# A change to a kernel

A Trainium2 kernel in raw Bass. Each change is traced through the code before it is run; then its result is given, and at the end why.

## The inputs

From the reference program:

~~~python
D_MODEL = 2048
BATCH = 1
SEQ = 512
DEPTH = 1
DEC_BATCH = 1
DEC_SEQ = 32
PAST_LEN = 128
CHUNK = 64
Q_BLOCK = 128
EPS = 1e-6
NEG_INF = -1e30
N_MOD = 6
MLA_HEADS = 8
QK_NOPE = 128
QK_ROPE = 64
V_HEAD = 128
KV_LORA = 512
ROPE_THETA = 10000.0
FOX_HEADS = 8
FOX_HEAD_DIM = 128
FORGET_BIAS_INIT = 2.0
PEER_HEADS = 8
N_KEYS = 128
N_EXPERTS = N_KEYS * N_KEYS
PEER_QDIM = 256
PEER_TOPK = 16
PEER_BLOCK = 128
MLA_Q_COLS = MLA_HEADS * (QK_NOPE + QK_ROPE)
FOX_COLS = FOX_HEADS * FOX_HEAD_DIM
SPLIT_0 = MLA_Q_COLS
SPLIT_1 = SPLIT_0 + KV_LORA
SPLIT_2 = SPLIT_1 + QK_ROPE
SPLIT_3 = SPLIT_2 + 3 * FOX_COLS
SPLIT_4 = SPLIT_3 + FOX_HEADS
SPLIT_5 = SPLIT_4 + D_MODEL
IN_COLS = SPLIT_5 + D_MODEL
kernel_name = "mla_fox_peer_streaming_encoder_step"
_drawn_inputs = setup_inputs
def setup_inputs(seed: int = 0) -> dict:
    key = jax.random.key(seed)
    ks = jax.random.split(key, 32)
    nrm = lambda k, shape, sc: jax.random.normal(k, shape, jnp.float32) * sc
    d = D_MODEL
    return {
        'x_prompt': nrm(ks[0], (BATCH, SEQ, d), 1.0),
        'x_sample': nrm(ks[1], (DEC_BATCH, DEC_SEQ, d), 1.0),
        'c_prompt': nrm(ks[2], (BATCH, d), 1.0),
        'c_sample': nrm(ks[3], (DEC_BATCH, d), 1.0),
        'cache_mla_latent': nrm(ks[4], (DEPTH, DEC_BATCH, PAST_LEN, KV_LORA), 1.0),
        'cache_mla_krope': nrm(ks[5], (DEPTH, DEC_BATCH, PAST_LEN, QK_ROPE), 1.0),
        'cache_fox_k': nrm(ks[6], (DEPTH, DEC_BATCH, PAST_LEN, FOX_HEADS, FOX_HEAD_DIM), 1.0),
        'cache_fox_v': nrm(ks[7], (DEPTH, DEC_BATCH, PAST_LEN, FOX_HEADS, FOX_HEAD_DIM), 1.0),
        'cache_fox_logf': jax.nn.log_sigmoid(nrm(ks[8], (DEPTH, DEC_BATCH, PAST_LEN, FOX_HEADS), 1.0) + FORGET_BIAS_INIT),
        'w_ada': nrm(ks[9], (DEPTH, d, N_MOD * d), 0.5 * d ** -0.5),
        'b_ada': nrm(ks[10], (DEPTH, N_MOD * d), 0.02),
        'norm1_g': 1.0 + nrm(ks[11], (DEPTH, d), 0.02),
        'w_in': nrm(ks[12], (DEPTH, d, IN_COLS), d ** -0.5),
        'fox_fbias': FORGET_BIAS_INIT + nrm(ks[13], (DEPTH, FOX_HEADS), 0.5),
        'kv_norm_g': 1.0 + nrm(ks[14], (DEPTH, KV_LORA), 0.02),
        'w_ukv': nrm(ks[15], (DEPTH, KV_LORA, MLA_HEADS * (QK_NOPE + V_HEAD)), KV_LORA ** -0.5),
        'w_o_mla': nrm(ks[16], (DEPTH, MLA_HEADS * V_HEAD, d), (MLA_HEADS * V_HEAD) ** -0.5),
        'w_o_fox': nrm(ks[17], (DEPTH, FOX_COLS, d), FOX_COLS ** -0.5),
        'w_out': nrm(ks[18], (DEPTH, d, d), d ** -0.5),
        'norm2_g': 1.0 + nrm(ks[19], (DEPTH, d), 0.02),
        'peer_wq': nrm(ks[20], (DEPTH, d, PEER_HEADS * PEER_QDIM), d ** -0.5),
        'peer_keys1': nrm(ks[21], (DEPTH, N_KEYS, PEER_QDIM // 2), (PEER_QDIM // 2) ** -0.5),
        'peer_keys2': nrm(ks[22], (DEPTH, N_KEYS, PEER_QDIM // 2), (PEER_QDIM // 2) ** -0.5),
        'peer_u': nrm(ks[23], (DEPTH, N_EXPERTS, d), d ** -0.5),
        'peer_v': nrm(ks[24], (DEPTH, N_EXPERTS, d), 1.0),
        'final_g': 1.0 + nrm(ks[25], (d,), 0.02),
    }
def setup_inputs(seed=0):
    import zlib
    import numpy as np
    out = dict(_drawn_inputs(seed))
    spreads = {}
    factors = {'cache_mla_krope': 2.912,
     'cache_fox_logf': 20.399,
     'norm1_g': 2.987,
     'kv_norm_g': 2.995,
     'final_g': 7.396,
     'norm2_g': 2.872}
    for name, (base, spread) in spreads.items():
        noise = np.random.default_rng([zlib.crc32(name.encode()), seed]).standard_normal(out[name].shape)
        drawn = base * np.exp(spread * noise) if base else spread * noise
        out[name] = __import__('jax').numpy.asarray(drawn.astype(out[name].dtype))
    for name, factor in factors.items():
        out[name] = (out[name] * factor).astype(out[name].dtype)
    return out
~~~

## The kernel

This version passes the check below. Parts that the changes do not touch are left out, as marked.

~~~python
import numpy as np
import concourse.bass as bass
from concourse import mybir
from contextlib import ExitStack
D, TP, TS, PAST = 2048, 512, 32, 128
T = TP + TS
P = 128
KC = D // P
NH, HD, ROPE, LORA = 8, 128, 64, 512
NKEY = T + PAST
QT = TP // P
NT = QT + 1
HALF = T // 2
# ... lines 14 to 19 left out
PH, NK, TOPK = 8, 128, 16
SLOTS = PH * TOPK
RING = 4
FB = 8
GR = 4
N_MOD = 6 * KC
ADA_A = 2 * KC
# ... lines 27 to 37 left out
DN = 3
TD = DN * P
NB = B_UT + NK * NK // P
S_AT = [(2, 0), (3, 0), (2, 128), (4, 0), (3, 256)]
S_W = [128 * (t + 1) for t in range(QT)] + [TS + PAST]
P_AT = [0, 128, 384, 768, 1280]
P_W = P_AT[-1] + S_W[-1]
# ... lines 45 to 47 left out
def rows(t):
    return P if t < QT else TS
# ... lines 50 to 57 left out
def build(nc, wstream, x_t, c_t, c_rows, b_ada, g1, g2, kvg, final_g, fbias, lat_cache, kr_cache, kf_cache, vf_cache,
          logf_cache, keys, peer_u, peer_v, aug_ones, consts, outs):
    F32, U32 = mybir.dt.float32, mybir.dt.uint32
    ACT, ALU, AX = mybir.ActivationFunctionType, mybir.AluOpType, mybir.AxisListType
# ... lines 62 to 66 left out
    with ExitStack() as ctx:
        def sb(name, shape, dt=F32):
            return ctx.enter_context(nc.sbuf_tensor(name, shape, dt))
        def sem(name):
            return ctx.enter_context(nc.semaphore(name))
        ring = sb("ring", [P, RING, D])
        hreg = sb("hreg", [P, KC, T])
        oreg = sb("oreg", [P, KC, T])
# ... lines 75 to 84 left out
        def area(name, w, p=P):
            return arena[0:p, offs[name]:offs[name] + w]
        v_tok = area("v", CW_A).rearrange("p (t c) -> p t c", t=6)
        lat_tok = arena[:, 0:NT * LORA].rearrange("p (t c) -> p t c", t=NT)
        latT = area("latT", 4 * NKEY).rearrange("p (k t) -> p k t", k=4)
# ... lines 90 to 98 left out
        prob = area("prob", P_W)
# ... lines 100 to 130 left out
        late = sb("late", [P, 2 * D])
        crow = late.rearrange("p (g n) -> p g n", g=2)
        fgb = late[:, 0:D]
        krT = sb("krT", [ROPE, NKEY])
# ... lines 135 to 137 left out
        kvgb = sb("kvgb", [P, LORA])
        keyT = sb("keyT", [P, 2, NK])
        cT = sb("cT", [P, KC, 2])
        bad = sb("bad", [P, N_MOD])
        g1T = sb("g1T", [P, KC])
        g2T = sb("g2T", [P, KC])
        mod = sb("mod", [P, N_MOD, 2])
        cf = sb("cf", [P, KC, 2])
        rstd = sb("rstd", [P, T])
        stat = sb("stat", [P, 4, NT])
# ... lines 148 to 153 stand in the diff
        idx8 = sb("idx8", [P, 4, GR], U32)
        got = sb("got", [P, 2, GR])
        stage = sb("stage", [P, 2, TD])
# ... lines 157 to 159 left out
        NS = TP * SLOTS // P + TS * SLOTS // P
        SL = NT * SLOTS
        experts = late[:, D:D + SL].bitcast(U32)
        at_dot = late[:, D + SL:D + 2 * SL].bitcast(U32)
        gates = late[:, D + 2 * SL:D + 3 * SL]
        gsum = sb("gsum", [P, NT * PH])
        wts = sb("wts", [P, NS])
        pb = [ctx.enter_context(nc.psum_tensor(f"pb{i}", [P, 512], F32)) for i in range(8)]
        w_in = [sem(f"w_in{r}") for r in range(RING)]
        w_used = [sem(f"w_used{r}") for r in range(RING)]
        small_in = sem("small_in")
# ... lines 171 to 177 stand in the diff
        out_s = sem("out_s")
        sq_ok, ssq_ok, var_ok, rstd_ok = sem("sq_ok"), sem("ssq_ok"), sem("var_ok"), sem("rstd_ok")
        silu_ok = sem("silu_ok")
        ada_ok, row_ok, col_ps, col_ok = sem("ada_ok"), sem("row_ok"), sem("col_ps"), sem("col_ok")
        cf_ok, hn_ok, h_ok, h_half = sem("cf_ok"), sem("hn_ok"), sem("h_ok"), sem("h_half")
        tokm = sem("tokm")
        tokm_ev = sem("tokm_ev")
        lat_ss, lat_rs, lat_ok = sem("lat_ss"), sem("lat_rs"), sem("lat_ok")
# ... lines 186 to 192 stand in the diff
        rope_in, rope_ok = sem("rope_in"), sem("rope_ok")
        krt_ps, krt_ok = sem("krt_ps"), sem("krt_ok")
        s_ok, mx_ok, exp_ok, prob_ok = sem("s_ok"), sem("mx_ok"), sem("exp_ok"), sem("prob_ok")
# ... lines 196 to 200 left out
        q_ok, sc_ps, sc_ok = sem("q_ok"), sem("sc_ps"), sem("sc_ok")
# ... lines 202 to 213 left out
        ht_ps, ht_ok = sem("ht_ps"), sem("ht_ok")
# ... lines 215 to 218 left out
        block = ctx.enter_context(nc.Block())
        UB_MLA = 2
        UB_FOX = UB_MLA + 6 * NH
        UB_OUT = UB_FOX + 4 * NH
# ... lines 223 to 232 stand in the diff
            with sp.Fori(0, NB // RING) as i:
                for r in range(RING):
                    sp.wait_ge(w_used[r], i + 1)
                    sp.dma_start(ring[:, r, :], wstream[i * RING + r]).then_inc(w_in[r], 16)
            for b in range(NB // RING * RING, NB):
                sp.wait_ge(w_used[b % RING], b // RING + 1)
                sp.dma_start(ring[:, b % RING, :], wstream[b]).then_inc(w_in[b % RING], 16)
        @block.tensor
        def _(pe):
            def mm(out, lhsT, rhs, start=True, stop=True):
                return nc.tensor.matmul(out, lhsT, rhs, start=start, stop=stop)
            def tr(out, in_):
                p = in_.shape[0]
                return nc.tensor.transpose(out, in_, ident[0:p, 0:p])
            def blk(base, j, i=0, per=4):
                b = base + j
                pe.wait_ge(w_in[b % RING], 16 * (b // RING + 1) + 16 * (per // RING) * i)
                return b % RING
            def used(ins, slot):
                ins.then_inc(w_used[slot], 1)
            def ada_row(base, j, i, ps):
                s = blk(base, j, i)
                for k in range(KC):
                    last = mm(ps, cT[:, k, :], ring[:, s, k * P:(k + 1) * P], k == 0, k == KC - 1)
                last.then_inc(ada_ok, 1)
                pe.drain().then_inc(w_used[s], 1)
            def ada_cols(n, blocks, batch, ps):
                pe.wait_ge(row_ok, blocks)
                pe.wait_ge(col_ok, batch)
                for j in range(n):
                    last = mm(ps[:, 2 * j:2 * j + 2], mrow[:, j, :], ident[0:2, 0:2])
                last.then_inc(col_ps, 1)
            def sumsq():
# ... lines 266 to 276 stand in the diff
                    sumsq()
            def token_major(base, nblk, bank0, tiles, lhs, kper, first):
                for c in range(nblk):
                    s = blk(base, c)
                    for kk in range(kper):
# ... lines 282 to 284 left out
                        for t in tiles:
                            m = rows(t) if t < 5 else P
                            last = mm(pb[bank0 + t][0:m, :], lhs(k, t), ring[:, s, kk * 512:(kk + 1) * 512],
                                      k == 0, k == nblk * kper - 1)
                    used(last, s)
            def h_tile(k, t):
                return hreg[:, k, t * P:t * P + rows(t)]
# ... lines 292 to 308 stand in the diff
                for c in range(4):
                    last = tr(pb[t][:, c * P:c * P + m], lat_tok[0:m, t, c * P:(c + 1) * P])
                last.then_inc(latT_ps, 1)
            pe.wait_ge(logf_ok, 1)
            band = cn["band"]
            pe.wait_ge(rope_in, 2)
# ... lines 315 to 317 left out
            mm(pb[6][0:NH, PAST:PAST + TS], logf[0:TS, 4, :], band[0:TS, 0:TS], False, True).then_inc(cum_ps, 1)
            pe.wait_ge(latT_ok, NT)
            pe.wait_ge(cache_in, 16)
            pe.wait_ge(frow_ok, 1)
# ... lines 322 to 330 left out
            pe.wait_ge(f_z, 1)
            for t in range(NT):
                last = tr(pb[7][0:rows(t), t * ROPE:(t + 1) * ROPE], krT[:, t * P:t * P + rows(t)])
            last.then_inc(krt_ps, 1)
            pe.wait_ge(tokm_ev, 12)
            pe.wait_ge(krt_ok, 1)
            def project(s, lhs, m, src, width, unit0, i, per, ready=False):
                for hf in range(2):
                    u = unit0 + hf
                    pe.wait_ge(proj_free[hf], u // 2 + (per // 2) * i)
                    for k in range(src.shape[1]):
                        if ready and hf == 0:
                            pe.wait_ge(h_ok, KC + k + 1)
                        last = mm(pb[hf][0:m, 0:width], lhs(k), src[:, k, hf * width:(hf + 1) * width],
                                  k == 0, k == src.shape[1] - 1)
                    last.then_inc(proj, 1)
                return last
            def scores_mla(g):
# ... lines 349 to 351 left out
                for t in range(NT):
# ... lines 353 to 356 left out
                    last = mm(pb[b][0:m, c:c + S_W[t]], qr[:, q], krT[:, ks], False, True)
                last.then_inc(s_ok, 1)
            def scores_fox(g, h):
# ... lines 360 to 362 left out
                for t in range(NT):
                    m, (b, c) = rows(t), S_AT[t]
                    q = slice(t * P, t * P + m)
                    if t < QT:
                        mm(pb[b][0:m, c:c + S_W[t]], qn[:, q], kn[:, 0:S_W[t]], True, False)
                        last = mm(pb[b][0:m, c:c + S_W[t]], aug_q[:, q], aug_k[:, 0:S_W[t]], False, True)
                    else:
# ... lines 370 to 372 left out
                        last = mm(pb[b][0:m, c + TS:c + TS + PAST], aug_q[:, q], aug_k[:, T:NKEY], False, True)
                last.then_inc(s_ok, 1)
            def weighted_values(g):
                pe.wait_ge(prob_ok, g + 1)
                pe.wait_ge(o_ok, g + 1)
                def pt(bank, col, kt):
                    for t in range(kt, QT):
                        last = tr(pb[bank][:, col + (t - kt) * P:col + (t - kt + 1) * P],
# ... lines 381 to 398 left out
            def proj_mla(i):
                s = blk(B_MLA, 2, i)
                last = project(s, lambda k: ring[:, s, k * P:(k + 1) * P], P, hreg, HALF, UB_MLA, i, 6)
# ... lines 402 to 423 left out
            def proj_fox(i):
                s = blk(B_FOX, 2, i)
                project(s, lambda k: ring[:, s, k * P:(k + 1) * P], P, hreg, HALF, UB_FOX, i, 4)
                pe.drain().then_inc(w_used[s], 1)
                s2 = blk(B_FOX, 3, i)
                project(s2, lambda k: ring[:, s2, k * P:(k + 1) * P], P, hreg, HALF, UB_FOX + 2, i, 4)
                pe.drain().then_inc(w_used[s2], 1)
            def keys_out(h):
                pe.wait_ge(o_ok, NH + h + 1)
                for t in range(NT):
                    m = rows(t)
                    o = pb[5][0:m, t * P:(t + 1) * P] if t < QT else pb[6][0:m, 0:P]
                    last = tr(o, kn[:, t * P:t * P + m])
                last.then_inc(kt_ps, 1)
# ... lines 438 to 452 left out
            with pe.Fori(0, KC) as i:
                def unit(hf, q, s, off, src, k0, n):
                    for k in range(n):
                        last = mm(pb[4 * hf + q][:, 0:HALF], ring[:, s, off + k * P:off + (k + 1) * P],
# ... lines 457 to 462 left out
                pe.drain().then_inc(w_used[sf], 1)
                so = blk(B_MERGE, 2, i)
                for hf in range(2):
                    unit(hf, 2, so, 0, oreg, 0, NH)
                    unit(hf, 3, so, NH * P, oreg, NH, NH)
                pe.drain().then_inc(w_used[so], 1)
                sm = blk(B_MERGE, 3, i)
                for hf in range(2):
                    unit(hf, 0, sm, 0, hreg, 0, KC).then_inc(mg_ps, 1)
# ... lines 472 to 478 stand in the diff
                    project(s, lambda k: ring[:, s, k * P:(k + 1) * P], P, merged, HALF, UB_OUT + 2 * j, i, 4)
                    pe.drain().then_inc(w_used[s], 1)
            pe.wait_ge(sq_ok, 2)
# ... lines 482 to 484 left out
            pe.wait_ge(small_in, 16 * NSMALL)
            with pe.Fori(0, KC // 4) as i:
                for j in range(4):
                    s = blk(B_WQ, j, i)
                    project(s, lambda k: ring[:, s, k * P:(k + 1) * P], P, hreg, HALF, UB_WQ + 2 * j, i, 8, j == 0)
                    pe.drain().then_inc(w_used[s], 1)
                    pe.wait_ge(q_ok, 4 * i + j + 1)
                    pe.wait_ge(sc_ok, 4 * i + j + 1)
                    for t in range(NT):
                        m = rows(t)
                        o = pb[2][0:m, t * P:(t + 1) * P] if t < QT else pb[3][0:m, 0:P]
                        last = mm(o, qn_peer[:, t * P:t * P + m], keyT[:, j % 2, :])
                    last.then_inc(sc_ps, 1)
            def gate2_rows(g):
                for k in range(KC):
                    c = 4 + k // 4
                    last = mm(pb[c][:, (k % 4) * P:(k % 4 + 1) * P],
                              mod[:, 5 * KC + k, g:g + 1].to_broadcast([P, P]), ident)
                last.then_inc(g2_ps, 1)
            def tokens_of(src, t, m, s):
                for k in range(KC):
                    last = tr(pb[4 + k // 4][0:m, (k % 4) * P:(k % 4 + 1) * P], src[:, k, t * P:t * P + m])
                last.then_inc(s, 1)
            def dense(t0, t1):
                with pe.Fori(t0, t1) as i:
                    for j in range(4):
                        s = blk(B_UT, j, i)
                        pe.wait_ge(a_free[j], i + 1)
                        for k in range(KC):
                            last = mm(pb[j][:, 0:TD], ring[:, s, k * P:(k + 1) * P], hreg[:, k, 0:TD], k == 0, k == KC - 1)
# ... lines 515 to 527 stand in the diff
                pe.wait_ge(acc_free, n)
                if t == QT:
                    gate2_rows(1)
                    pe.wait_ge(g2_ok, 2)
                tokens_of(oreg, t, rows(t), x2t_ps)
            pe.wait_ge(acc_ok, 1)
            for c in range(4):
                last = mm(pb[c][0:TS, :], cn["stack"][:, 0:TS], accs[NT - 1][:, c * 512:(c + 1) * 512])
            last.then_inc(sum_ps, 1)
        @block.scalar
        def _(act):
            def a(out, in_, fn=ACT.Copy, **kw):
# ... lines 540 to 561 stand in the diff
                    for g, cols in enumerate((slice(0, TP), slice(TP, T))):
                        a(hreg[:, k, cols], hreg[:, k, cols], ACT.Identity, scale=cf[:, k, g:g + 1],
                          bias=mod[:, scale0 + k, g:g + 1]).then_inc(*((h_ok, 1) if g else (h_half, 1)))
            def copy_rows(n, blocks, batch, src):
                act.wait_ge(col_ps, batch)
# ... lines 567 to 577 stand in the diff
                a(lat_tok[0:m, t, :], pb[t][0:m, :], ACT.Square, accum_out=stat[0:m, 0, t:t + 1])
            act.drain().then_inc(lat_ss, 1)
            def rope_copy(bank, unit, kf, u):
                act.wait_ge(proj, u)
                act.wait_ge(rope_ok, kf)
                a(rope_x, pb[bank][0:ROPE, 0:HALF])
                a(rope_r[0:32, :], pb[bank][32:64, 0:HALF])
# ... lines 585 to 591 stand in the diff
            act.wait_ge(f_z, 1)
            a(fw[:, 2, :], fw[:, 1, :], ACT.Exp, scale=-1.0)
            act.drain()
            a(fw[:, 3, :], fw[:, 2, :], ACT.Ln, bias=1.0)
            act.drain().then_inc(f_l, 1)
            for t in range(NT):
                act.wait_ge(latT_ps, t + 1)
                m = rows(t)
                a(latT[:, :, t * P:t * P + m], pb[t][:, :].rearrange("p (c t) -> p c t", c=4)[:, :, 0:m]).then_inc(latT_ok, 1)
# ... lines 601 to 619 left out
            def copy_pt(g):
                act.wait_ge(pt_ps, 3 * g + 1)
                act.wait_ge(pv_ok, g + 1)
                act.wait_ge(aug_st, 64)
# ... lines 624 to 636 left out
            def evict_mla(i):
                act.wait_ge(s_ok, i)
                for hf in range(2):
                    act.wait_ge(proj, UB_MLA + hf + 1 + 6 * i)
                    a(qn[:, hf * HALF:(hf + 1) * HALF], pb[hf][:, 0:HALF]).then_inc(proj_free[hf], 1)
                for hf in range(2):
                    rope_copy(hf, 0, 2 + 2 * i + hf, UB_MLA + 2 + hf + 1 + 6 * i)
                    act.drain().then_inc(proj_free[hf], 1)
                    act.drain().then_inc(rope_in, 1)
# ... lines 646 to 663 left out
            def evict_fox(i):
                act.wait_ge(s_ok, NH + i)
                act.wait_ge(kt_ps, i)
                for hf in range(2):
                    act.wait_ge(proj, UB_FOX + hf + 1 + 4 * i)
                    a(qn[:, hf * HALF:(hf + 1) * HALF], pb[hf][:, 0:HALF], scale=SC_FOX).then_inc(proj_free[hf], 1)
                for hf in range(2):
                    act.wait_ge(proj, UB_FOX + 2 + hf + 1 + 4 * i)
                    a(kn[:, hf * HALF:(hf + 1) * HALF], pb[hf][:, 0:HALF]).then_inc(proj_free[hf], 1)
# ... lines 673 to 693 left out
            with act.Fori(0, KC) as i:
                for hf in range(2):
                    act.wait_ge(mg_ps, 2 * i + hf + 1)
                    act.wait_ge(mg_free[hf], i + 1)
                    a(sg[:, 2 * hf, :], pb[4 * hf][:, 0:HALF], ACT.Sigmoid)
# ... lines 699 to 705 stand in the diff
            with act.Fori(0, KC // 4) as i:
                for j in range(4):
                    n = 4 * i + j
                    for hf in range(2):
                        act.wait_ge(proj, UB_WQ + 2 * j + hf + 1 + 8 * i)
                        a(qn_peer[:, hf * HALF:(hf + 1) * HALF], pb[hf][:, 0:HALF]).then_inc(proj_free[hf], 1)
# ... lines 712 to 716 left out
                    act.drain().then_inc(sc_ok, 1)
            def dense_out(i, first=False):
                for j in range(4):
                    act.wait_ge(a_ps, 4 * i + j + 1)
                    if not first or j >= 2:
                        act.wait_ge(a_st[j % 2], 32 * i + 16 * (j // 2))
                    a(stage[:, j % 2, :], pb[j][:, 0:TD]).then_inc(a_free[j], 1)
                    act.wait_ge(a_free[j], i + 2)
                    act.dma_start(dots_dram[bass.ds(P * (4 * i + j), P), :], stage[:, j % 2, :]).then_inc(a_st[j % 2], 16)
            def to_sbuf(dst, banks, m):
                for c in range(4):
                    a(dst[0:m, c * 512:(c + 1) * 512], pb[banks + c][0:m, :])
# ... lines 729 to 745 stand in the diff
                dense_out(i)
            def gelu(n, c0, w):
                act.wait_ge(dot_ok, n + 1)
                a(wts[:, c0:c0 + w], wts[:, c0:c0 + w], ACT.Gelu).then_inc(gelu_ok, 1)
            gelu(0, (QT - 1) * SLOTS, SLOTS)
            gelu(1, QT * SLOTS, TS)
            with act.Fori(D1, NK // 4) as i:
                dense_out(i)
            def dots_in(c):
                with act.Fori(c * CH // FB, (c + 1) * CH // FB) as i:
                    for lap in range(2):
                        act.wait_ge(ss_in[lap], 16 * GR * (i + 1))
                        a(wts[:, bass.ds(FB * i + GR * lap, GR)], got[:, lap, :]).then_inc(ss_free[lap], 1)
                act.drain().then_inc(dot_ok, 1)
                gelu(2 + c, c * CH, CH)
            def finish(n, t):
# ... lines 762 to 766 left out
                a(stat[0:m, 1, t:t + 1], stat[0:m, 1, t:t + 1], ACT.Sqrt).then_inc(y_rs2, 1)
                act.wait_ge(y_ok, n + 1)
                dst = y_p[0, t * P:(t + 1) * P, :] if t < QT else y_s[0, :, :]
# ... lines 770 to 777 stand in the diff
                    act.wait_ge(y_ok, NT - 1)
                    to_sbuf(g2b, 4, P)
                    act.drain().then_inc(g2_ok, 1)
# ... lines 781 to 783 left out
        @block.vector
        def _(dve):
            v = nc.vector
            def mod_out(n, batch, idx, ps):
                dve.wait_ge(col_ps, batch + 2)
                v.tensor_tensor(mod[:, bass.ds(idx, n), :], ps.rearrange("p (n g) -> p n g", g=2),
                                bad[:, bass.ds(idx, n)].rearrange("p (n o) -> p n o", o=1).to_broadcast([P, n, 2]),
                                ALU.add).then_inc(col_ok, 1)
            def mod_blocks(base, js, i, idx):
                for q, j in enumerate(js):
                    b = base + j
                    sl = b % RING
                    dve.wait_ge(w_in[sl], 16 * (b // RING + 1) + 16 * i)
# ... lines 797 to 801 left out
                    v.tensor_tensor_reduce(out=ring[:, sl, :], in0=ring[:, sl, :], in1=crow[:, 1, :], scale=1.0, scalar=0.0,
                                           op0=ALU.mult, op1=ALU.add, accum_out=msum[:, q, 1:2]).then_inc(w_used[sl], 1)
                dve.drain()
                n = len(js)
                v.reduce_sum(msum[:, 0:n, 0:1].rearrange("p n o -> p (n o)"), part[:, 0:n, :], AX.X)
                dve.drain()
# ... lines 808 to 845 stand in the diff
            v.reciprocal(stat[:, 1, :], stat[:, 1, :])
            dve.drain().then_inc(lat_rs, 1)
            def rotate(dst, hf, n):
                dve.wait_ge(rope_in, n)
                cols = slice(hf * HALF, (hf + 1) * HALF)
                v.tensor_tensor(rope_x, rope_x, cn["cos"][0:ROPE, cols], ALU.mult)
                v.tensor_tensor(rope_r, rope_r, cn["sin"][0:ROPE, cols], ALU.mult)
# ... lines 853 to 857 left out
            dve.wait_ge(f_ps, 1)
# ... lines 859 to 866 left out
            dve.drain().then_inc(f_z, 1)
            dve.wait_ge(lat_rs, 2)
            for t in range(NT):
                m = rows(t)
                v.scalar_tensor_tensor(lat_tok[0:m, t, :], pb[t][0:m, :], stat[0:m, 1, t:t + 1], kvgb[0:m, :],
                                       ALU.mult, ALU.mult).then_inc(lat_ok, 1)
            dve.wait_ge(f_l, 1)
# ... lines 874 to 878 left out
            dve.drain().then_inc(logf_ok, 1)
            dve.wait_ge(cum_ps, 1)
# ... lines 881 to 884 left out
            dve.drain().then_inc(frow_ok, 1)
# ... lines 886 to 924 left out
            with dve.Fori(0, KC) as i:
                mod_blocks(B_MERGE, (1,), i, 4 * KC + i)
                for hf in range(2):
                    dve.wait_ge(sig_ok, 2 * i + hf + 1)
                    s0, s1 = sg[:, 2 * hf, :], sg[:, 2 * hf + 1, :]
                    v.tensor_tensor(s0, s0, pb[4 * hf + 2][:, 0:HALF], ALU.mult)
                    v.tensor_tensor(s1, s1, pb[4 * hf + 3][:, 0:HALF], ALU.mult)
# ... lines 932 to 940 stand in the diff
                        dve.wait_ge(proj, UB_OUT + 2 * j + hf + 1 + 4 * i)
                        parts = [(0, HALF, 0)] if hf == 0 else [(HALF, TP, 0), (TP, T, 1)]
                        for a_, b_, g in parts:
                            xr = oreg[:, bass.ds(2 * i + j, 1), a_:b_].rearrange("p o t -> p (o t)")
                            v.scalar_tensor_tensor(xr, pb[hf][:, a_ - hf * HALF:b_ - hf * HALF],
                                                   mod[:, bass.ds(2 * KC + 2 * i + j, 1), g:g + 1].rearrange("p o g -> p (o g)"),
                                                   xr, ALU.mult, ALU.add)
                        dve.drain().then_inc(proj_free[hf], 1)
                    xr = oreg[:, bass.ds(2 * i + j, 1), :].rearrange("p o t -> p (o t)")
# ... lines 950 to 958 stand in the diff
            def top16(src, rest, val, ind):
                n = len(src)
                for q in range(n):
                    v.max(val[q][:, 0:8], src[q])
                dve.drain()
                for q in range(n):
                    v.max_index(ind[q][:, 0:8], val[q][:, 0:8], src[q])
# ... lines 966 to 975 left out
            with dve.Fori(0, PH // 2) as i:
                for b in range(2):
                    h = 2 * i + b
                    dve.wait_ge(sc_ok, 4 * i + 2 * b + 3)
# ... lines 980 to 1029 left out
            def dot_products(n, t, q0, trips, off):
                dve.wait_ge(ht_ok, n + 1)
                with dve.Fori(q0, q0 + trips) as i:
                    for e in range(FB):
                        r, lap = e % GR, e // GR
                        dve.wait_ge(g_in[r], 32 * i + 16 * (lap + 1))
                        v.tensor_tensor_reduce(out=vring[:, r, :], in0=vring[:, r, :], in1=h2_tok[n], scale=1.0, scalar=0.0,
                                               op0=ALU.mult, op1=ALU.add, accum_out=dots[:, e:e + 1]).then_inc(g_used[r], 1)
# ... lines 1038 to 1050 left out
            def values(n, q0, trips, off):
                acc = accs[n]
                with dve.Fori(q0, q0 + trips) as i:
                    for e in range(FB):
                        r, lap = e % GR, e // GR
                        dve.wait_ge(g_in[r], 32 * i + 16 * (lap + 1))
                        v.scalar_tensor_tensor(acc, vring[:, r, :], wts[:, bass.ds(FB * (i + off) + e, 1)], acc, ALU.mult, ALU.add)
                        dve.drain().then_inc(g_used[r], 1)
            def finish(n, t):
# ... lines 1060 to 1085 left out
                v.scalar_tensor_tensor(y[0:m, :], y[0:m, :], st, fgb[0:m, :], ALU.mult, ALU.mult).then_inc(y_ok, 1)
            late = (QT - 1) * TRIP
# ... lines 1088 to 1092 left out
            values(0, q, h, late - q)
            weights(1, QT * SLOTS, TS)
            clear(NT - 1)
            values(NT - 1, q + h, TRIP_S, late + TRIP - q - h)
            values(0, q + h + TRIP_S, AHEAD, late - q - TRIP_S)
            finish(0, QT - 1)
# ... lines 1099 to 1109 stand in the diff
        def _(pool):
            g = nc.gpsimd
            pool.sem_inc(rt_used, 2)
            for s in w_used + mg_free + g_used + a_free + ss_free + [sc_ok, col_ps, col_ok, o_ok, pv_ok]:
# ... lines 1114 to 1117 left out
            pool.wait_ge(logf_ok, 1)
            pool.dma_start(lf_p[0, 0].rearrange("(t p) h -> p t h", p=P), logf[:, 0:QT, :]).then_inc(out_s, 16)
            pool.dma_start(lf_s[0, 0], logf[0:TS, QT, :]).then_inc(out_s, 16)
            pool.wait_ge(frow_ok, 1)
            pool.dma_start(aug_q_dram[:, 0, :], frow[:, 0, 0:T]).then_inc(aug_st, 16)
            pool.dma_start(aug_k_dram[:, 1, :], frow[:, 1, :]).then_inc(aug_st, 16)
            pool.dma_start(aug_q_dram[:, 1, :], aug_ones[:, 0:T]).then_inc(aug_st, 16)
            pool.dma_start(aug_k_dram[:, 0, :], aug_ones).then_inc(aug_st, 16)
            pool.wait_ge(krt_ok, 1)
            pool.dma_start(kr_p[0, 0].rearrange("(t p) d -> p t d", p=P), ktok[:, 0:QT, 0:ROPE]).then_inc(out_s, 16)
            pool.dma_start(kr_s[0, 0], ktok[0:TS, QT, 0:ROPE]).then_inc(out_s, 16)
# ... lines 1129 to 1145 left out
            pool.wait_ge(aug_st, 64)
            kfp_o = kf_p[0, 0].rearrange("(t p) h d -> p t h d", p=P)
            with pool.Fori(0, NH) as i:
                pool.wait_ge(s_ok, NH + i)
                pool.sem_inc(pool_on, 1)
                pool.dma_start(aug_q, aug_q_dram[bass.ds(i, 1)].rearrange("o r t -> (o r) t")).then_inc(aug_in, 16)
                pool.dma_start(aug_k, aug_k_dram[bass.ds(i, 1)].rearrange("o r t -> (o r) t")).then_inc(aug_in, 16)
# ... lines 1153 to 1155 left out
                pool.dma_start(kfp_o[:, :, bass.ds(i, 1), :].rearrange("p t o d -> p t (o d)"), ktok[:, 0:QT, :]).then_inc(kt_out, 16)
                pool.dma_start(kf_s[0, 0, :, bass.ds(i, 1), :].rearrange("s o d -> s (o d)"), ktok[0:TS, QT, :]).then_inc(kt_out, 16)
            pool.wait_ge(route_ok, 1)
            def index(src, c, place, s, n, free=None):
# ... lines 1160 to 1163 left out
                g.tensor_copy(idx, src[:, bass.ds(c, GR)]).then_inc(s, 1)
# ... lines 1165 to 1167 left out
            def gather_row(table, idx, r, n):
                pool.wait_ge(g_used[r], n)
                pool.sem_inc(pool_on, 1)
                g.indirect_dma_start(out=vring[:, r, :], out_offset=None, in_=table,
                                     in_offset=bass.IndirectOffsetOnAxis(ap=idx[:, r:r + 1], axis=0)).then_inc(g_in[r], 16)
            def gather_dot(idx, lap, r):
                g.indirect_dma_start(out=got[:, lap, r:r + 1], out_offset=None, in_=dots_dram.rearrange("e (t o) -> (e t) o", o=1),
                                     in_offset=bass.IndirectOffsetOnAxis(ap=idx[:, r:r + 1], axis=0)).then_inc(ss_in[lap], 16)
            def gathers(table, q, off, dots=()):
                for lap in range(2):
                    rows_ = index(experts, FB * (q + off) + GR * lap, lap, idx_ok[0], 2 * q + lap + 1)
                    share = [(i, l2) for i in dots for l2 in range(2)]
                    share = share[len(dots) * lap:len(dots) * (lap + 1)]
                    at = [(index(at_dot, FB * i + GR * l2, 2 + l2, idx_ok[1], 2 * i + l2 + 1, (ss_free[l2], i + 1)), l2)
                          for i, l2 in share]
                    for r in range(GR):
                        gather_row(table, rows_, r, 2 * q + lap + 1)
                        for idx, l2 in at:
                            gather_dot(idx, l2, r)
            late = (QT - 1) * TRIP
            with pool.Fori(0, TRIP + TRIP_S) as q:
                gathers(peer_u, q, late)
            q0 = TRIP + TRIP_S
            with pool.Fori(q0, q0 + TRIP - AHEAD) as q:
                gathers(peer_v, q, late - q0)
            q1 = q0 + TRIP - AHEAD
            with pool.Fori(q1, q1 + TRIP_S) as q:
                gathers(peer_v, q, late + TRIP - q1)
            for j in range(2):
# ... lines 1197 to 1208 stand in the diff
            pool.wait_ge(kt_out, 32 * NH)
            pool.wait_ge(lat_out, 32)
def kernel(**inp):
    import concourse.bacc as bacc
    from concourse.bass_utils import run_bass_kernel_spmd
    x = {k: np.ascontiguousarray(v) for k, v in inp.items()}
# ... lines 1215 to 1218 left out
    def block(w):
        return w.reshape(-1, P, w.shape[1]).transpose(1, 0, 2).reshape(P, -1)
    def pad(*parts):
        b = np.zeros((P, D), np.float32)
        at = 0
        for p_ in parts:
            b[:, at:at + p_.shape[1]] = p_
            at += p_.shape[1]
        return b
    w_in, w_ada, ukv = x["w_in"][0], x["w_ada"][0], x["w_ukv"][0]
    q_w = HD + ROPE
    o_lat = NH * q_w
    o_kr = o_lat + LORA
    o_fox = o_kr + ROPE
    o_f = o_fox + 3 * NH * HD
    o_gm = o_f + NH
# ... lines 1235 to 1239 left out
    stream = np.empty((NB, P, D), np.float32)
    n = [0]
    def put(b):
        stream[n[0]] = b
        n[0] += 1
    for j in range(ADA_A):
# ... lines 1246 to 1252 stand in the diff
    for h in range(NH):
        put(ada_t(2 * KC + 2 * h))
        put(ada_t(2 * KC + 2 * h + 1))
        put(block(w_in[:, h * q_w:h * q_w + HD]))
        put(pad(block(w_in[:, h * q_w + HD:(h + 1) * q_w]), block(ukv_h[:, h, 0])))
# ... lines 1258 to 1332 left out
~~~

## The check

Each version is built for the chip and then run in the instruction-level simulator with its race detector on. The run must end, and the outputs must be finite and agree with the reference within bounds. A version can fail by a data race, a semaphore race, a deadlock, NaN or inf, wrong values, a read of memory that it has not written, or a refusal by the build. The simulator fills memory that was never written with NaN and refuses most reads of bytes that still belong to an earlier tile.

## Change 1, to the kernel above

~~~diff
--- before.py
+++ after.py
@@ -148,6 +148,7 @@
         fb = sb("fb", [P, NH])
         fw = sb("fw", [P, 6, NT * NH])
         logf = sb("logf", [P, 6, NH])
+        fT = area("prob", T, NH)
         frow = area("probT", 2 * NKEY, NH).rearrange("p (r t) -> p r t", r=2)
         mrow = sb("mrow", [2, 4, P])
         dots = sb("dots", [P, FB])
@@ -171,7 +172,7 @@
         c_in, cst_in = sem("c_in"), sem("cst_in")
         crow_in, crow_ok, fg_in = sem("crow_in"), sem("crow_ok"), sem("fg_in")
         x_in = sem("x_in")
-        x_in2 = sem("x_in2")
+        x_in2 = [sem(f"x_in2_{j}") for j in range(2)]
         cache_in = sem("cache_in")
         kfp_in = sem("kfp_in")
         vfp_in = sem("vfp_in")
@@ -186,7 +187,7 @@
         latT_ps, latT_ok = sem("latT_ps"), sem("latT_ok")
         lat_out = sem("lat_out")
         v_out = sem("v_out")
-        f_ps, f_z, f_l, logf_ok, cum_ps, frow_ok, aug_st = (sem("f_ps"), sem("f_z"), sem("f_l"), sem("logf_ok"),
+        f_in, f_ps, f_z, f_l, logf_ok, cum_ps, frow_ok, aug_st = (sem("f_in"), sem("f_ps"), sem("f_z"), sem("f_l"), sem("logf_ok"),
                                                             sem("cum_ps"), sem("frow_ok"), sem("aug_st"))
         proj = sem("proj")
         proj_free = [sem(f"proj_free{b}") for b in range(2)]
@@ -223,10 +224,12 @@
         UB_WQ = UB_OUT + 2 * KC
         AD_A = KC // 2
         NSMALL = 8
+        A_PARTS = ((0, ADA_A // 4 - 2), (ADA_A // 4 - 2, ADA_A // 4))
         ORDER = [QT - 1] + list(range(DN)) + [QT]
         D0, D1 = 2, 17
         AHEAD = SLOTS // FB // 4
-        CH = SLOTS // 2
+        CH = FB * AHEAD
+        NCH = SLOTS // CH
         TRIP, TRIP_S = SLOTS // FB, TS * SLOTS // P // FB
         @block.sync
         def _(sp):
@@ -266,11 +269,11 @@
                 for hf in range(2):
                     mm(pb[hf][:, 0:HALF], cn["ones"], rstd[:, hf * HALF:(hf + 1) * HALF]).then_inc(ssq_ok, 1)
             pe.wait_ge(silu_ok, 1)
-            pe.wait_ge(cst_in, 16)
-            for t0 in (0, ADA_A // 8):
-                with pe.Fori(t0, t0 + ADA_A // 8) as i:
+            for t0, t1 in A_PARTS:
+                with pe.Fori(t0, t1) as i:
                     for j in range(4):
                         ada_row(0, j, i, pb[2 + j][0:2, 0:P])
+                    pe.wait_ge(cst_in, 16)
                     ada_cols(4, 4 * i + 4, i + 1, pb[6])
                 if t0 == 0:
                     pe.wait_ge(sq_ok, 1)
@@ -292,17 +295,17 @@
             token_major(B_CKV, CKV, 0, range(NT), h_tile, 4, 0)
             pe.drain().then_inc(tokm, 1)
             s = blk(B_KRF, 0)
+            kf_w = ROPE + NH
             for hf in range(2):
                 for k in range(KC):
-                    last = mm(pb[5 + hf][0:ROPE, 0:HALF], ring[:, s, k * ROPE:(k + 1) * ROPE],
+                    last = mm(pb[5 + hf][0:kf_w, 0:HALF], ring[:, s, k * kf_w:(k + 1) * kf_w],
                               hreg[:, k, hf * HALF:(hf + 1) * HALF], k == 0, k == KC - 1)
                 last.then_inc(proj, 1)
+            pe.drain().then_inc(w_used[s], 1)
+            pe.wait_ge(f_in, 1)
             for t in range(NT):
-                for k in range(KC):
-                    last = mm(pb[7][0:rows(t), t * NH:(t + 1) * NH], h_tile(k, t),
-                              ring[:, s, KC * ROPE + k * NH:KC * ROPE + (k + 1) * NH], k == 0, k == KC - 1)
+                last = tr(pb[7][0:rows(t), t * NH:(t + 1) * NH], fT[:, t * P:t * P + rows(t)])
             last.then_inc(f_ps, 1)
-            pe.drain().then_inc(w_used[s], 1)
             for t in range(NT):
                 pe.wait_ge(lat_ok, t + 1)
                 m = rows(t)
@@ -472,7 +475,6 @@
                 pe.drain().then_inc(w_used[sm], 1)
             for b in range(2):
                 pe.wait_ge(mg_free[b], KC + 1)
-            pe.wait_ge(x_in2, 16)
             with pe.Fori(0, KC // 2) as i:
                 for j in range(2):
                     s = blk(B_OUT, 2 + j, i)
@@ -515,13 +517,17 @@
                         last.then_inc(a_ps, 1)
                         pe.drain().then_inc(w_used[s], 1)
             gate2_rows(0)
+            pe.wait_ge(sc_ok, KC + 1)
+            dense(0, 1)
             pe.wait_ge(g2_ok, 1)
-            for n, t in enumerate((QT - 1, QT)):
-                tokens_of(hreg, t, rows(t), ht_ps)
-                pe.wait_ge(ht_ok, n + 1)
+            tokens_of(hreg, QT - 1, P, ht_ps)
+            dense(1, D0)
+            pe.wait_ge(ht_ok, 1)
+            tokens_of(hreg, QT, TS, ht_ps)
+            dense(D0, D0 + 1)
+            pe.wait_ge(ht_ok, 2)
             tokens_of(oreg, QT - 1, P, x2t_ps)
-            pe.wait_ge(sc_ok, KC + 1)
-            dense(0, NK // 4)
+            dense(D0 + 1, NK // 4)
             for n, t in enumerate(ORDER):
                 if n == 0:
                     continue
@@ -540,22 +546,13 @@
                 return nc.scalar.activation(out, in_, fn, **kw)
             act.dma_start(cT[:, :, :], c_t).then_inc(c_in, 16)
             act.dma_start(cst[:, :], consts).then_inc(cst_in, 16)
-            act.dma_start(oreg[:, :, :], x_t).then_inc(x_in, 16)
             act.dma_start(bad[:, :], b_ada).then_inc(small_in, 16)
-            act.dma_start(g1T[:, :], g1).then_inc(small_in, 16)
-            act.dma_start(g2T[:, :], g2).then_inc(small_in, 16)
-            act.dma_start(kvgb[:, :], kvg.to_broadcast([P, LORA])).then_inc(small_in, 16)
-            act.dma_start(fb[:, :], fbias.to_broadcast([P, NH])).then_inc(small_in, 16)
-            act.dma_start(keyT[:, :, :], keys).then_inc(small_in, 16)
-            act.dma_start(late[:, :], c_rows.to_broadcast([P, 2 * D])).then_inc(crow_in, 16)
-            act.dma_start(logf[:, 5, :], logf_cache).then_inc(small_in, 16)
-            act.dma_start(krT[:, T:NKEY], kr_cache).then_inc(small_in, 16)
-            act.dma_start(latT[:, :, T:NKEY], lat_cache).then_inc(cache_in, 16)
             act.wait_ge(c_in, 16)
             a(cT[:, :, :], cT[:, :, :], ACT.Silu).then_inc(silu_ok, 1)
-            def norm(n, scale0):
+            def root(n):
                 act.wait_ge(var_ok, n + 1)
                 a(rstd[:, :], rstd[:, :], ACT.Sqrt).then_inc(rstd_ok, 1)
+            def norm(n, scale0):
                 with act.Fori(0, KC) as k:
                     act.wait_ge(hn_ok, n * KC + k + 1)
                     act.wait_ge(cf_ok, n + 1)
@@ -567,11 +564,25 @@
                 for j in range(n):
                     act.wait_ge(ada_ok, blocks - n + j + 1 if len(src) > 1 else blocks)
                     a(mrow[:, j, :], src[j] if len(src) > 1 else src[0][:, j * P:(j + 1) * P]).then_inc(row_ok, 1)
-            with act.Fori(0, ADA_A // 4) as i:
+            def rows_trip(i):
                 copy_rows(4, 4 * i + 4, i + 1, [pb[2 + j][0:2, 0:P] for j in range(4)])
+            for i in range(4):
+                rows_trip(i)
+                act.dma_start(oreg[:, 4 * i:4 * i + 4, :], x_t[:, 4 * i:4 * i + 4, :]).then_inc(x_in, 16)
+            for dst, src in ((g1T[:, :], g1), (g2T[:, :], g2), (kvgb[:, :], kvg.to_broadcast([P, LORA])),
+                             (fb[:, :], fbias.to_broadcast([P, NH])), (keyT[:, :, :], keys), (logf[:, 5, :], logf_cache),
+                             (krT[:, T:NKEY], kr_cache)):
+                act.dma_start(dst, src).then_inc(small_in, 16)
+            rows_trip(4)
+            act.dma_start(latT[:, :, T:NKEY], lat_cache).then_inc(cache_in, 16)
+            act.dma_start(late[:, :], c_rows.to_broadcast([P, 2 * D])).then_inc(crow_in, 16)
+            rows_trip(5)
+            root(0)
+            with act.Fori(*A_PARTS[1]) as i:
+                rows_trip(i)
+            norm(0, 0)
             act.wait_ge(crow_in, 16)
             a(late[:, :], late[:, :], ACT.Silu).then_inc(crow_ok, 1)
-            norm(0, 0)
             act.wait_ge(tokm, 1)
             for t in range(NT):
                 m = rows(t)
@@ -585,7 +596,10 @@
                 a(rope_r[32:64, :], pb[bank][0:32, 0:HALF])
                 return act.drain()
             for hf in range(2):
-                rope_copy(5 + hf, hf, hf, hf + 1).then_inc(rope_in, 1)
+                rope_copy(5 + hf, hf, hf, hf + 1)
+                a(fT[:, hf * HALF:(hf + 1) * HALF], pb[5 + hf][ROPE:ROPE + NH, 0:HALF])
+                act.drain().then_inc(rope_in, 1)
+            act.drain().then_inc(f_in, 1)
             act.wait_ge(lat_rs, 1)
             a(stat[:, 1, :], stat[:, 1, :], ACT.Sqrt)
             act.drain().then_inc(lat_rs, 1)
@@ -699,7 +713,9 @@
                     a(sg[:, 2 * hf + 1, :], pb[4 * hf + 1][:, 0:HALF], ACT.Sigmoid)
                     act.drain().then_inc(sig_ok, 1)
             act.wait_ge(mg_ps, 2 * KC)
-            act.dma_start(oreg[:, :, :], x_t).then_inc(x_in2, 16)
+            act.dma_start(oreg[:, 0:4, :], x_t[:, 0:4, :]).then_inc(x_in2[0], 16)
+            act.dma_start(oreg[:, 4:KC, :], x_t[:, 4:KC, :]).then_inc(x_in2[1], 16)
+            root(1)
             norm(1, 3 * KC)
             act.dma_start(fgb, final_g.to_broadcast([P, D])).then_inc(fg_in, 16)
             act.wait_ge(s_clear, 1)
@@ -729,17 +745,17 @@
             act.wait_ge(g2_ps, 1)
             to_sbuf(g2b, 4, P)
             act.drain().then_inc(g2_ok, 1)
+            dense_out(0, True)
             act.wait_ge(ht_ps, 1)
             to_sbuf(h2_tok[0], 4, P)
             act.drain().then_inc(ht_ok, 1)
+            with act.Fori(1, D0) as i:
+                dense_out(i)
             act.wait_ge(ht_ps, 2)
             for g in range(4):
                 for c in range(4):
                     a(h2_tok[1][32 * g:32 * g + TS, c * 512:(c + 1) * 512], pb[4 + c][0:TS, :])
             act.drain().then_inc(ht_ok, 1)
-            dense_out(0, True)
-            with act.Fori(1, D0) as i:
-                dense_out(i)
             act.wait_ge(smx_in, 1)
             a(gates[:, :], gates[:, :], ACT.Exp).then_inc(smx_ok, 1)
             with act.Fori(D0, D1) as i:
@@ -770,8 +786,8 @@
                 act.dma_start(dst, accs[n][0:m, :]).then_inc(y_out[n % 2], 16)
             dots_in(0)
             for n, t in enumerate(ORDER):
-                for c in (2 * t + 1, 2 * t + 2):
-                    if 1 <= n <= DN and c < 2 * DN:
+                for c in range(NCH * t + 1, NCH * (t + 1) + 1):
+                    if 1 <= n <= DN and c < NCH * DN:
                         dots_in(c)
                 if t == QT:
                     act.wait_ge(g2_ps, 2)
@@ -808,38 +824,49 @@
                 v.tensor_tensor(mod[:, bass.ds(idx, n), :], msum[:, 0:n, :],
                                 bad[:, bass.ds(idx, n)].rearrange("p (n o) -> p n o", o=1).to_broadcast([P, n, 2]), ALU.add)
                 dve.drain()
-            def norm(n, src, g, scale0):
+            def norm(n):
                 for hf in range(2):
                     dve.wait_ge(ssq_ok, 2 * n + hf + 1)
                     v.tensor_scalar(rstd[:, hf * HALF:(hf + 1) * HALF], pb[hf][:, 0:HALF], 1.0 / D, EPS, ALU.mult, ALU.add)
                 dve.drain()
                 v.reciprocal(rstd[:, :], rstd[:, :])
                 dve.drain().then_inc(var_ok, 1)
-            def norm2(n, src, g, scale0):
+            def scaled(n):
                 dve.wait_ge(rstd_ok, n + 1)
+                with dve.Fori(0, KC) as k:
+                    v.tensor_tensor(hreg[:, bass.ds(k, 1), :].rearrange("p o t -> p (o t)"),
+                                    oreg[:, bass.ds(k, 1), :].rearrange("p o t -> p (o t)"), rstd[:, :], ALU.mult).then_inc(hn_ok, 1)
+            def coefs(g, scale0):
                 v.tensor_scalar(cf[:, :, :], mod[:, scale0:scale0 + KC, :], 1.0, None, ALU.add)
                 dve.drain()
                 v.tensor_tensor(cf[:, :, :], cf[:, :, :], g[:, :].rearrange("p (k o) -> p k o", o=1).to_broadcast([P, KC, 2]), ALU.mult)
                 dve.drain().then_inc(cf_ok, 1)
-                with dve.Fori(0, KC) as k:
-                    v.tensor_tensor(hreg[:, bass.ds(k, 1), :].rearrange("p o t -> p (o t)"),
-                                    src[:, bass.ds(k, 1), :].rearrange("p o t -> p (o t)"), rstd[:, :], ALU.mult).then_inc(hn_ok, 1)
             v.memset(stat[:, :, :], 1.0)
             v.memset(logf[:, 0:5, :], 0.0)
             v.memset(fw[:, :, :], 0.0)
-            dve.wait_ge(x_in, 16)
+            def squares(k):
+                dve.wait_ge(x_in, 16 * (k + 1))
+                v.tensor_tensor(hreg[:, 4 * k:4 * k + 4, :], oreg[:, 4 * k:4 * k + 4, :], oreg[:, 4 * k:4 * k + 4, :], ALU.mult)
+            for t0, t1 in A_PARTS:
+                if t0 == 0:
+                    for i in range(t1):
+                        if i == 0:
+                            dve.wait_ge(small_in, 16)
+                        if 1 <= i <= 4:
+                            squares(i - 1)
+                        if i == 5:
+                            dve.drain()
+                            v.reduce_sum(rstd[:, :], hreg[:, :, :].rearrange("p k t -> p t k"), AX.X)
+                            dve.drain().then_inc(sq_ok, 1)
+                        mod_out(4, i, 4 * i, pb[6][:, 0:8])
+                    norm(0)
+                    scaled(0)
+                else:
+                    with dve.Fori(t0, t1) as i:
+                        mod_out(4, i, 4 * i, pb[6][:, 0:8])
+            dve.drain()
             dve.wait_ge(small_in, 16 * NSMALL)
-            v.tensor_tensor(hreg[:, :, :], oreg[:, :, :], oreg[:, :, :], ALU.mult)
-            dve.drain()
-            v.reduce_sum(rstd[:, :], hreg[:, :, :].rearrange("p k t -> p t k"), AX.X)
-            dve.drain().then_inc(sq_ok, 1)
-            for t0 in (0, ADA_A // 8):
-                with dve.Fori(t0, t0 + ADA_A // 8) as i:
-                    mod_out(4, i, 4 * i, pb[6][:, 0:8])
-                if t0 == 0:
-                    norm(0, oreg, g1T, KC)
-            dve.drain()
-            norm2(0, oreg, g1T, KC)
+            coefs(g1T, KC)
             dve.wait_ge(lat_ss, 1)
             v.tensor_scalar(stat[:, 1, :], stat[:, 0, :], 1.0 / LORA, EPS, ALU.mult, ALU.add)
             dve.drain()
@@ -932,9 +959,8 @@
                     dve.drain()
                     v.tensor_tensor(merged[:, bass.ds(i, 1), hf * HALF:(hf + 1) * HALF].rearrange("p o t -> p (o t)"), s0, s1, ALU.add)
                     dve.drain().then_inc(mg_free[hf], 1)
-            dve.wait_ge(x_in2, 16)
             v.memset(rstd[:, :], 0.0)
-            with dve.Fori(0, KC // 2) as i:
+            def add_out(i):
                 mod_blocks(B_OUT, (0, 1), i, 5 * KC + 2 * i)
                 for j in range(2):
                     for hf in range(2):
@@ -950,9 +976,16 @@
                     v.tensor_tensor(hreg[:, 0, :], xr, xr, ALU.mult)
                     dve.drain()
                     v.tensor_tensor(rstd[:, :], rstd[:, :], hreg[:, 0, :], ALU.add)
+            dve.wait_ge(x_in2[0], 16)
+            with dve.Fori(0, 2) as i:
+                add_out(i)
+            dve.wait_ge(x_in2[1], 16)
+            with dve.Fori(2, KC // 2) as i:
+                add_out(i)
             dve.drain().then_inc(sq_ok, 1)
-            norm(1, oreg, g2T, 4 * KC)
-            norm2(1, oreg, g2T, 4 * KC)
+            norm(1)
+            coefs(g2T, 4 * KC)
+            scaled(1)
             dve.wait_ge(proj_free[1], UB_WQ // 2)
             v.memset(s_head[:, :, QT, :, :], 0.0)
             dve.drain().then_inc(s_clear, 1)
@@ -1099,11 +1132,10 @@
             q += TRIP + TRIP_S
             for n in range(1, 1 + DN):
                 clear(n)
-                for hf in range(2):
-                    c = 2 * (n - 1) + hf
+                for c in range(NCH * (n - 1), NCH * n):
                     weights(2 + c, c * CH, CH)
-                    values(n, q, TRIP // 2, c * TRIP // 2 - q)
-                    q += TRIP // 2
+                    values(n, q, AHEAD, c * AHEAD - q)
+                    q += AHEAD
                 finish(n, n - 1)
             finish(NT - 1, QT)
         @block.gpsimd
@@ -1197,12 +1229,11 @@
                 pool.wait_ge(a_st[j], 16 * NK // 2)
             q1 += TRIP_S
             with pool.Fori(0, AHEAD) as i:
-                gathers(peer_v, i + q1, late - q0 - TRIP_S, [2 * i, 2 * i + 1])
+                gathers(peer_v, i + q1, late - q0 - TRIP_S, [i])
             q0 += TRIP + TRIP_S
-            half = TRIP // 2
-            with pool.Fori(0, DN * TRIP - half) as i:
-                gathers(peer_v, i + q0, -q0, [i + half])
-            with pool.Fori(DN * TRIP - half, DN * TRIP) as i:
+            with pool.Fori(0, DN * TRIP - AHEAD) as i:
+                gathers(peer_v, i + q0, -q0, [i + AHEAD])
+            with pool.Fori(DN * TRIP - AHEAD, DN * TRIP) as i:
                 gathers(peer_v, i + q0, -q0)
             pool.wait_ge(out_s, 64)
             pool.wait_ge(v_out, 32)
@@ -1246,7 +1277,7 @@
         put(ada(j))
     for c in range(CKV):
         put(block(w_in[c * 512:(c + 1) * 512, o_lat:o_kr]))
-    put(pad(block(w_in[:, o_kr:o_fox]), block(w_in[:, o_f:o_gm])))
+    put(pad(block(np.concatenate([w_in[:, o_kr:o_fox], w_in[:, o_f:o_gm]], axis=1))))
     ukv_h = ukv.reshape(LORA, NH, 2, HD)
     for c in range(MLAV):
         put(block(ukv_h[:, 4 * c:4 * c + 4, 1].reshape(LORA, 512)))
~~~

### Trace

1. The hunks, in order.
 - `fT = area("prob", T, NH)`: 8 partitions, 544 columns of the arena.
 - `x_in2` becomes two semaphores; `f_in` is new; `A_PARTS`, `CH = FB * AHEAD`, `NCH`.
 - PE: ada loop split; `cst_in` wait moved into the loop; KRF matmul widened to 72 rows, then transposes of `fT` into pb[7]; `x_in2` wait dropped; `dense` interleaved with `tokens_of`.
 - ACT: DMA order, `root`/`norm` split, `x_t` in four parts, `fT` copies, `x_in2` parts, `dense_out` order, `dots_in` chunks.
 - DVE: `norm`/`scaled`/`coefs`, `squares`, `add_out`, chunked `weights`/`values`.
 - Pool: `gathers` with one dot group per trip. Host: KRF block packed as 72 columns.

2. Ada trips. KC = 16, ADA_A = 32, so `A_PARTS` = (0,6),(6,8). ACT runs `rows_trip(0..5)`, `root(0)`, then trips 6, 7. DVE runs `mod_out` for 0..5, `norm(0)`, `scaled(0)`, then 6, 7. PE runs six trips, waits `sq_ok` 1, `sumsq`, then 6, 7. `sq_ok` comes from DVE at i == 5 before `mod_out(4, 5, ...)`, which needs `x_in` 64 from the DMAs issued after `rows_trip(0..3)`. Does `rows_trip(4)` wait for DVE in a cycle? PE's `ada_cols` waits `col_ok` = i+1; Pool pre-increments `col_ok`, so trip 4 needs `mod_out` 3, which precedes `squares(3)` on DVE at i == 4. `squares(3)` needs `x_in` 64, issued after `rows_trip(3)`. No cycle.

3. `x_in` is one semaphore shared by four DMAs in flight, and `squares(k)` waits `16*(k+1)`. The DMAs are issued from ACT after `rows_trip(0)`, `(1)`, `(2)`, `(3)`. Can `x_in >= 16` be met by increments of the second DMA? The Trainium skill on DMA states that each of up to 16 engines posts its own +1, that completion is not FIFO per issuing engine, and that two DMAs in flight sharing one semaphore let a wait for 16·(k+1) pass before DMA k has landed. Does anything keep DMA 1 from being issued before DMA 0's wait? `squares(0)` runs on DVE at i == 1, after `mod_out` 0. ACT issues DMA 0 after `rows_trip(0)`, then `rows_trip(1)`, whose `col_ps` wait is for batch 1, then DMA 1.

4. `copy_rows(n, blocks, batch, src)` has `act.wait_ge(col_ps, batch)`. `col_ps` is pre-incremented by Pool, since it is in the list of `sem_inc`; the DVE waits `col_ps` >= `batch + 2`, so the value after `ada_cols` of trip i is i+2. `rows_trip(1)` needs `col_ps` 2, meaning PE finished `ada_cols` of trip 0. PE's `ada_cols` of trip 1 waits `col_ok` = 2, meaning `mod_out` 0 done. ACT's `rows_trip(1)` copies need `ada_ok` 5..8, from `ada_row` of trip 1, whose own wait is on the ring only. So DMA 1 may be issued while `mod_out` 0 has not run, and certainly without waiting for `squares(0)`. DMA 0's completion is waited on by nobody on ACT.

5. How far ahead can DMA issue run? DMA 2 comes after `rows_trip(2)`, which needs `col_ps` 3, thus PE trip 1's columns, thus `col_ok` 2 = `mod_out` 0. `squares(0)` stands after `mod_out` 0. DMA 3 needs `col_ps` 4, thus `col_ok` 3, thus `mod_out` 1, which follows `squares(0)` and its wait on DVE. So DMA 0 and DMA 1 (and 2) can be outstanding together while `squares(0)` waits for 16. The value 16 may then be composed of parts of DMA 0 and DMA 1: a wait that different increments can meet. Does a line close it? The only completion-dependent link is `squares(0)` itself. The cst and c DMAs use other semaphores, and no ACT wait on `x_in` is printed.

6. Is the same sharing used elsewhere as an accepted pattern? `small_in` is waited at its full total, 16·8 = 128, with eight DMAs: bad, g1, g2, kvg, fb, keys, logf and kr. That total is unambiguous. But `dve.wait_ge(small_in, 16)` at i == 0, before `mod_out(4, 0, ...)` reads `bad`, is a partial wait. `bad` is issued first; the other seven are issued only after `rows_trip(3)` and DMA 3. `rows_trip(3)` needs `col_ps` 4, thus `mod_out` 1 done, thus the wait at 16 already passed. So that partial wait is unambiguous: only `bad` can count. This one closes by the `col_ps`/`col_ok` chain. The contrast leaves step 5 open for `x_in`. The ring uses one semaphore per slot, and `x_in2` is split into two semaphores so each has a single DMA.

7. Remaining places on the front. KRF: width 72, 16·72 = 1152 columns, host concatenation gives the same packing through `block`. `pb[5+hf][64:72]` read by ACT starts at partition 64, a quadrant start, and `fT` starts at partition 0. The write to `fT` lies in the `prob` area; whether lat_tok (arena columns 0..2559) overlaps it rests on `offs`, left out. `tr(pb[7], fT[...])` uses `ident[0:8,0:8]`; PE waits `f_in`, after ACT's drain. The `rope_copy` waits `proj` hf+1, and hf = 1 waits `rope_ok` 1 from DVE after `rope_in` 1, unchanged.

8. `coefs` and `norm`: `hn_ok` from `scaled(0)`, 16 increments; ACT's `norm(0,0)` waits `cf_ok` 1, after trips 6, 7. `rstd` between `sumsq` and `scaled`: DVE writes `rstd` after both `ssq_ok`. PE's trips 6, 7 use pb[2..6], sumsq uses pb[0..1]. `scaled(0)` writes `hreg` after `dve.drain()` and the reduction. `oreg` is read complete, since by `squares(3)` the total is 64.

9. Dense and tokens: `tokens_of` uses pb[4..7], dense pb[0..3]. PE `dense(0,1)` pairs with `dense_out(0, True)`, waiting `a_free[j]`, then `ht_ps` 1, `dense(1,2)`, `ht_ps` 2, then `dense(2,3)` and `ht_ok` 2; ACT's order matches up to `smx_in`, after which it runs `Fori(D0, D1)`. Its cover is partly left out.

10. Values: AHEAD = 128/8/4 = 4, CH = 32, NCH = 4. Trips: 4 + 48−4 dot groups 0..47; `dots_in(c)` runs 4 groups each, `c` 1..4, 5..8, 9..11 plus 0, twelve in all. `idx_ok[1]` counts 2i+l2+1; with one dot, share for lap 0 is (i,0), for lap 1 (i,1), so the order fits. The `x_in2` parts: `add_out` covers oreg chunks 0..3 in trips 0, 1, matching the first part.

11. Weighing. The counts, banks and handshakes printed line up, while `x_in` in step 5 has DMAs 0 and 1 outstanding together with the wait for 16 meetable by either. The Trainium skill on DMA gives it as a real hazard, and a race detector on semaphores would be expected to report it whatever the timing. The stale read of `oreg` would follow from the same cause. The forecast is a semaphore race at `dve.wait_ge(x_in, 16 * (k + 1))`.

Verdict before the run: it fails with a semaphore race (chance of passing: 14 in 100).

### Result

The version failed with a semaphore race.

~~~text
SemaphoreRace: Activation (I-2231) increments semaphore 114:x_in from 16 to 32 and is not ordered after DVE (I-3491)'s wait for it >= 16, which can be met by Activation (I-2221) (incremented it to 16) and also by this update: on hardware the wait may pass after either.
~~~

## Trying a fix

Step 5 found it: Activation's I-2221 takes `x_in` from 0 to 16, I-2231 from 16 to 32, and the second is unordered against DVE's I-3491 wait for 16 in `squares`. A repair must give each part of `x_t` its own count; waiting for 64 would lose the streaming.

~~~diff
--- before.py
+++ after.py
@@ -172,5 +172,5 @@
         c_in, cst_in = sem("c_in"), sem("cst_in")
         crow_in, crow_ok, fg_in = sem("crow_in"), sem("crow_ok"), sem("fg_in")
-        x_in = sem("x_in")
+        x_in = [sem(f"x_in_{k}") for k in range(4)]
         x_in2 = [sem(f"x_in2_{j}") for j in range(2)]
         cache_in = sem("cache_in")
@@ -569,5 +569,5 @@
             for i in range(4):
                 rows_trip(i)
-                act.dma_start(oreg[:, 4 * i:4 * i + 4, :], x_t[:, 4 * i:4 * i + 4, :]).then_inc(x_in, 16)
+                act.dma_start(oreg[:, 4 * i:4 * i + 4, :], x_t[:, 4 * i:4 * i + 4, :]).then_inc(x_in[i], 16)
             for dst, src in ((g1T[:, :], g1), (g2T[:, :], g2), (kvgb[:, :], kvg.to_broadcast([P, LORA])),
                              (fb[:, :], fbias.to_broadcast([P, NH])), (keyT[:, :, :], keys), (logf[:, 5, :], logf_cache),
@@ -846,5 +846,5 @@
             v.memset(fw[:, :, :], 0.0)
             def squares(k):
-                dve.wait_ge(x_in, 16 * (k + 1))
+                dve.wait_ge(x_in[k], 16)
                 v.tensor_tensor(hreg[:, 4 * k:4 * k + 4, :], oreg[:, 4 * k:4 * k + 4, :], oreg[:, 4 * k:4 * k + 4, :], ALU.mult)
             for t0, t1 in A_PARTS:
~~~

Each of the four semaphores receives one DMA's 16, so only that load can meet `squares(k)`'s wait, and all four waits precede `scaled(0)`. The cost is three more semaphores. The `small_in` wait for 16 is closed by the `col_ok` chain of step 6. What remains is a fault hidden behind this one, likely in the `fT` overlay, whose offsets are left out, or in the reordered dense work; the handshakes printed there line up. Chance of passing: 77 in 100.

The patched version passed the check.

The run confirms that one semaphore per `x_t` part removes the reported race and that no fault hidden behind it shows in the simulator; the patched version was not run on a chip. The patch cures the fault. The four-part load and its overlap with the ada trips stay, at the price of three more semaphores. Separate counts are not the only possible repair, although the try says "must": one `x_in` would also do if ACT waited for it to reach `16 * i` before it issued part `i`, since each increment would then be ordered after the ones that the earlier waits count. The forecast's suspicion of the `fT` overlay rested on left-out offsets, and the check reports no fault there.

## Why change 1 failed

For a wait for at least a count, an increment that it did not count is safe when it is ordered after the wait or after the increments that it counted. DMA 1 follows only the issue of DMA 0, not its landing. The Trainium skill's DMA page agrees: the engines post +1 separately, so on a chip `squares` could read stale `oreg` columns. Before the change, one `x_t` DMA and one wait for 16 protected these lines.

The trace in hindsight. The trace's forecast was right, and by the real cause. Steps 4 and 5 decided it: DMA 1 needs no progress past `squares(0)`, and nothing on ACT waits for DMA 0 to land.

Step 3 is false in "whose `col_ps` wait is for batch 1": `rows_trip(1)` passes `i + 1` = 2, as step 4 then uses. Step 8 is false in "DVE writes `rstd` after both `ssq_ok`": the first half is written after `ssq_ok` 1 alone; the halves are disjoint columns.

Step 7 left the `fT` overlap to unprinted `offs`, and step 9 part of its cover; the pass of the patched version, which keeps both, shows no fault there in the simulator. Step 6's closing of `small_in` holds: the patched version keeps that wait and passes.

To carry over. When one DMA is split into several on one semaphore, check each partial wait: a later DMA must not be issuable before that wait has passed or the counted DMAs have landed, otherwise its increments can meet it.
